# A change to a kernel

A Trainium2 kernel in raw Bass. Each change is traced through the code before it is run; then its result is given, and at the end why.

## The inputs

From the reference program:

~~~python
D_MODEL = 1024
BATCH = 1
SEQ = 256
DEPTH = 1
POOL_GROUPS = 4
POOL_WINDOWS = (2, 4, 8, 16)
POOL_GROUP_W = 128
POOL_W = POOL_GROUPS * POOL_GROUP_W
POOL_OUT_GROUP_W = D_MODEL // POOL_GROUPS
ATTN_HEADS = 16
HEAD_DIM = 64
ATTN_W = ATTN_HEADS * HEAD_DIM
Q_BLOCK = 128
N_BRANCH = 2
IN_W = POOL_W + 3 * ATTN_W + ATTN_HEADS + N_BRANCH * D_MODEL
PEER_HEADS = 8
N_KEYS = 128
N_EXPERTS = N_KEYS * N_KEYS
PEER_HALF = 128
PEER_KEY_DIM = 2 * PEER_HALF
PEER_TOPK = 16
TOK_CHUNK = 128
N_MOD = 6
EPS = 1e-6
NEG_INF = -1e30
SB_HEADS = 8
DIL_GROUPS = ((128, 1), (512, 4), (2048, 16))
DIL_HEADS_PER_GROUP = 4
N_DIL_GROUPS = len(DIL_GROUPS)
DIL_HEADS = DIL_HEADS_PER_GROUP * N_DIL_GROUPS
SB_WIDTH = SB_HEADS * HEAD_DIM
DIL_WIDTH = DIL_HEADS * HEAD_DIM
DIL_OUT_WIDTH = DIL_HEADS_PER_GROUP * HEAD_DIM
IN_COLS = 3 * SB_WIDTH + 3 * DIL_WIDTH + 2 * D_MODEL
ROPE_THETA = 10000.0
PEER_NKEYS = 128
PEER_EXPERTS = PEER_NKEYS * PEER_NKEYS
PEER_QDIM = 256
def setup_inputs(seed=0):
    out = dict(first_inputs(seed))
    for name, value in second_inputs(seed + 1).items():
        if name != "x":
            out[name + "_2"] = value
    return out
def setup_inputs(seed=0):
    import zlib
    import numpy as np
    out = dict(_drawn_inputs(seed))
    spreads = {}
    factors = {'norm1_g': 4.337,
     'pool_scale': 5.406,
     'norm2_g': 3.634,
     'b_ada_2': 6.018,
     'g_mix_2': 8.0,
     'g_ffn_2': 6.372,
     'g_final_2': 2.834}
    for name, (base, spread) in spreads.items():
        noise = np.random.default_rng([zlib.crc32(name.encode()), seed]).standard_normal(out[name].shape)
        drawn = base * np.exp(spread * noise) if base else spread * noise
        out[name] = __import__('jax').numpy.asarray(drawn.astype(out[name].dtype))
    for name, factor in factors.items():
        out[name] = (out[name] * factor).astype(out[name].dtype)
    return out
~~~

## The kernel

This version passes the check below. Parts that the changes do not touch are left out, as marked.

~~~python
from contextlib import ExitStack
import concourse.bass as bass
from concourse import mybir
F32 = mybir.dt.float32
U32 = mybir.dt.uint32
F32R = mybir.dt.float32r
ALU = mybir.AluOpType
ACT = mybir.ActivationFunctionType
AX = mybir.AxisListType.X
S = 256
D = 1024
KT = 8
# ... lines 13 to 19 left out
JG = 84
# ... lines 21 to 32 left out
PAIR0 = [sum(PAIRS[:i]) for i in range(16)]
N_PAIR = sum(PAIRS)
K_ID, K_ONE, K_IOTA, N_KC = 0, 128, 256, 384
K_P1 = 384
K_TRIF, K_ZERO, K_CAUS, K_BAND, K_SEL, K_FORM, N_P1 = 0, 512, 640, 768, 2816, 2824, 2828
K_P2 = K_P1 + N_P1
K_SM01, K_SNEG, K_TRII, K_PERM, K_COS, K_SIN, K_DIL, N_P2 = 0, 128, 256, 384, 512, 768, 1024, 2176
N_CONST = K_P2 + N_P2
W_POOLIN, W_F, W_Q, W_K, W_VV, W_GATE, W_OUT, W_WQ, W_U, W_V = 0, 4, 5, 13, 21, 29, 45, 53, 69, 197
# ... lines 42 to 47 stand in the diff
    DOT_AT.setdefault(46 + 2 * _m if _m < EARLY else JG - 1 + (_m - EARLY) * (NK - JG + 1) // (GK - EARLY), []).append(_m)
SUM_AT = {}
for _m in range(GK, N_GATHER):
    SUM_AT.setdefault(4 + (_m - GK) * 119 // GK, []).append(_m)
GELU_AT = 2
SQRT_AT = 14
RAW = [j >= JG - 1 or j in (5, 12, 19, 26, 33, 40) or j in range(45, 69, 2) or j in (71, 74, 77, 80) for j in range(NK)]
RAW_TILE = [any(RAW[j] and n == w + j for w in (W_U, W2_U) for j in range(NK)) for n in range(N_TILES)]
SPLIT = [RAW_TILE[:n + 1].count(False) for n in range(N_TILES)]
MODS = [0, 4, 1, 5, 2, 6, 3, 7] + list(range(8, 24))
N_START = 8
N_ROWS = 12
# ... lines 60 to 72 stand in the diff
    for j in range(NK):
        at = []
        for k in range(KT):
            if j >= JG:
                ks += 1
            if ks * NQ // (KT * (NK - 1 - JG)) > slots and slots <= NQ:
                at.append(k)
                slots += 1
        out.append(at)
    return out
SLOTS = u_slots()
SLOT0 = [sum(len(a) for a in SLOTS[:j]) for j in range(NK + 1)]
def gated_before(j):
    return max(SLOT0[j + 1] - 1, 0)
CHOICE = [80, 55] * 16 + [110, 150] + [105] * 8 + [55, 120] + [125, 125, 60, 125, 150, 125, 90] + [125, 125, 60, 125, 150, 125]
CHOSEN = {len(CHOICE) * o + 43: o for o in range(2)}
# ... lines 89 to 95 stand in the diff
            count += 1
        turns.append(count)
    return turns
TURNS = choice_turns()
def choose_steps(j):
    return TURNS[j]
WIDE = [not RAW[j] for j in range(NK)]
N_STEP = len(CHOICE)
def turn_of(step):
    return next(j for j in range(NK) if sum(TURNS[:j + 1]) > step)
PAIRED = [[turn_of(N_STEP * a + 31), min(turn_of(N_STEP * a + 34), JG - 2)] for a in range(2)]
EQUALS = [[turn_of(N_STEP * a + 43), min(turn_of(N_STEP * a + N_STEP - 1) + 1, JG - 2)] for a in range(2)]
POOL_ADDS = [WIDE[j] and not any(w[0] <= j <= w[1] for w in PAIRED + EQUALS) for j in range(NK)]
def added(blk, j):
    by = [WIDE[i] and POOL_ADDS[i] == POOL_ADDS[j] for i in range(NK)]
    return blk * sum(by) + sum(by[:j + 1])
def parted(blk, j):
    return blk * sum(WIDE) + sum(WIDE[:j + 1])
# ... lines 114 to 129 left out
    for blk in range(2):
# ... lines 131 to 145 left out
PLACE = {what: f for f, what in enumerate(PLAN)}
# ... lines 147 to 156 left out
SLOT_PLAN = slot_plan()
def times_done(blk, j):
    per = [gated_before(i) > 0 for i in range(NK)]
    return blk * sum(per) + sum(per[:j + 1])
# ... lines 161 to 165 left out
PART0 = [sum(len(parts_of(i)) for i in range(s)) for s in range(5)]
class Own:
    def __init__(self, e, sem):
        self.e, self.sem, self.n = e, sem, 0
# ... lines 170 to 179 left out
def two_block_kernel(nc, smalls, consts, fg1, fg2, cr1, cr2, x, wm1, wr1, win1, wf, wpool, wout1, wq1, sk1, u1, ur1, v1,
                     wr2, win2, wsb, wdil, wout2, wq2, sk2, u2, ur2, v2, out):
    with ExitStack() as ctx:
        def sb(name, shape, dt=F32):
            return ctx.enter_context(nc.sbuf_tensor(name, shape, dt))
        def sem(name):
            return ctx.enter_context(nc.semaphore(name))
# ... lines 187 to 194 left out
        KC = sb("KC", [128, N_KC])
        MC = sb("MC", [128, 96])
        GS = sb("GS", [128, 32])
        ST = sb("ST", [128, 48])
# ... lines 199 to 204 left out
        PB = [ctx.enter_context(nc.psum_tensor(f"PB{i}", [128, 512], F32)) for i in range(8)]
        s_small, s_x, s_kc, s_band = sem("s_small"), sem("s_x"), sem("s_kc"), sem("s_band")
        s_c2, s_wb, s_wd, s_out = sem("s_c2"), sem("s_wb"), sem("s_wd"), sem("s_out")
        s_fg = [sem("s_fg1"), sem("s_fg2")]
        s_slot = [sem(f"s_slot{i}") for i in range(NSLOT + N_MORE)]
        s_hi, s_lo, s_used = sem("s_hi"), sem("s_lo"), sem("s_used")
        s_pn = sem("s_pn")
        s_mdv = sem("s_mdv")
        s_silu, s_cond, s_mpe, s_mev, s_mcol, s_mod = sem("s_silu"), sem("s_cond"), sem("s_mpe"), sem("s_mev"), sem("s_mcol"), sem("s_mod")
        s_first = [sem(f"s_first{i}") for i in range(N_START)]
        s_chunk = [sem("s_chunk0"), sem("s_chunk1"), sem("s_chunk2")]
# ... lines 216 to 222 stand in the diff
        s_tr, s_gs, s_hv, s_hh, s_hl = sem("s_tr"), sem("s_gs"), sem("s_hv"), sem("s_hh"), sem("s_hl")
        s_dg, s_bp, s_bc, s_up, s_xu = sem("s_dg"), sem("s_bp"), sem("s_bc"), sem("s_up"), sem("s_xu")
        s_zv, s_za, s_fl, s_fo, s_zp = sem("s_zv"), sem("s_za"), sem("s_fl"), sem("s_fo"), sem("s_zp")
        s_pool, s_ro, s_form, s_hfree = sem("s_pool"), sem("s_ro"), sem("s_form"), sem("s_hfree")
        s_sc, s_nm, s_ex, s_sd = sem("s_sc"), sem("s_nm"), sem("s_ex"), sem("s_sd")
        s_tp, s_pt, s_pv, s_sg, s_y, s_ob = sem("s_tp"), sem("s_pt"), sem("s_pv"), sem("s_sg"), sem("s_y"), sem("s_ob")
        s_ev, s_ea, s_z, s_l1, s_lg, s_z2, s_az, s_be = (
            sem("s_ev"), sem("s_ea"), sem("s_z"), sem("s_l1"), sem("s_lg"), sem("s_z2"), sem("s_az"), sem("s_be"))
        s_raw, s_rot, s_rope, s_ps, s_os = sem("s_raw"), sem("s_rot"), sem("s_rope"), sem("s_ps"), sem("s_os")
        s_vs, s_vd = sem("s_vs"), sem("s_vd")
        s_br, s_bt, s_mt = sem("s_br"), sem("s_bt"), sem("s_mt")
# ... lines 234 to 259 left out
        ident = KC[:, K_ID:K_ID + 128]
        ones = KC[:, K_ONE:K_ONE + 128]
# ... lines 262 to 270 left out
        CRX = ar(15360, D)
# ... lines 272 to 345 left out
        def landed(e, what):
            s, _, count = SLOT_PLAN[PLACE[what]]
            e.wait_ge(s_slot[s], 16 * count)
# ... lines 349 to 356 left out
        def row_chunk(g):
            if g < 24:
                return ROWS1[:, ROW_SLOT[g], :, :]
            if g >= 24 + N_EARLY + N_MID:
                return ar(0, 2, D)
            return ROWS2[:, NEXT_SLOT[g], :, :] if g < 24 + N_EARLY else ROWS3[:, ROW_SLOT[g], :, :]
        def nth(g):
            return g if g < N_START else g - N_ROWS
        def chunk_landed(g):
            if g < N_START:
                return s_first[g], 16
            if 20 <= g < 24:
                return s_first[g - 20], 32
            if g >= 24 + N_EARLY + N_MID:
                return s_last, 16 * (g - 23 - N_EARLY - N_MID)
# ... lines 372 to 378 stand in the diff
            return PB[b], o, MR0[:, g, :] if g < N_START else MR4[:, g - 20, :]
        def chunk_source(g):
            return wm1[nth(g)].rearrange("u p (k n) -> p u k n", k=4)
        def dense(m):
            return HX[:, m, :].rearrange("p (s n) -> p s n", s=2)[:, :, 0:T]
        def both_parts(b):
            return PB[b][:, 0:2 * T].rearrange("p (s n) -> p s n", s=2)
        def row_source(g):
            return wr1[g - N_START] if g < 24 else wr2[g - 24]
        def sync_program(e):
# ... lines 389 to 394 left out
            def first_chunks(g0):
                for g in range(g0, g0 + 4):
                    e.dma_start(chunk(g), chunk_source(g)).then_inc(chunk_landed(g)[0], 16)
            first_chunks(0)
            for f, (kind, i) in enumerate(PLAN):
# ... lines 400 to 421 left out
                if (kind, i) == ("w", W_VV):
                    e.wait_ge(s_zp, 5)
                    e.dma_start(CRX, cr2).then_inc(s_crx, 16)
# ... lines 425 to 437 left out
                    e.dma_start(C2, consts[:, K_P2:K_P2 + N_P2]).then_inc(s_c2, 16)
                if (kind, i) == ("w", W2_GATE + 4):
                    e.wait_ge(s_ps, 4)
                    e.dma_start(WB, wsb.rearrange("(k p) n -> p k n", p=128)).then_inc(s_wb, 16)
                    e.wait_ge(s_rope, 6)
                    e.dma_start(WD, wdil.rearrange("(k p) n -> p k n", p=128)).then_inc(s_wd, 16)
            for a in range(2):
                e.wait_ge(s_fin, a + 1)
                e.dma_start(out.rearrange("(a p) d -> a p d", p=128)[a], OUT[:, a, :]).then_inc(s_out, 16)
            e.wait_ge(s_out, 32)
        def tensor_program(e):
            def busy(b, n):
                for _ in range(n):
                    e.matmul(PB[b][:, 0:128], ident, ones, start=True, stop=True)
            def three(o, ah, al, bh, bl, start, stop):
                e.matmul(o, ah, bh, start=start, stop=False)
                e.matmul(o, ah, bl, start=False, stop=False)
                return e.matmul(o, al, bh, start=False, stop=stop)
            def half(b, j, n, h0=None):
                wh, wl = (t.rearrange("p (k n) -> p k n", k=KT) for t in (hi(n), lo(n)))
                tile_ready(e, n)
                for k in range(KT):
                    if h0 is not None and k % 2 == 0:
                        e.wait_ge(s_hl, h0 + k // 2 + 1)
                    r = three(PB[b][:, 256 * j:256 * j + 256], wh[:, k, :], wl[:, k, :], HH[:, k, :], HL[:, k, :],
                              k == 0, k == KT - 1)
                r.then_inc(s_used, 1)
            def rows_half(bs, u, n, h0=None, step=2):
                wh, wl = (t.rearrange("p (k n) -> p k n", k=4) for t in (hi(n), lo(n)))
                tile_ready(e, n)
                for a, b in enumerate(bs):
                    tok = slice(128 * a, 128 * a + 128)
                    for k in range(4):
                        kk = 4 * u + k
                        if h0 is not None and kk % step == 0:
                            e.wait_ge(s_hl, h0 + kk // step + 1)
                        r = three(PB[b][:, 0:256], HH[:, kk, tok], HL[:, kk, tok], wh[:, k, :], wl[:, k, :],
                                  kk == 0, kk == KT - 1)
# ... lines 476 to 478 left out
            def columns(g):
                m = MODS[g]
                rows = chunk_sums(g)[2]
# ... lines 482 to 484 left out
                for j in range(2):
                    r = e.matmul(PB[0][:, 2 * m + j:2 * m + j + 1], rows[:, 128 * j:128 * j + 128], ones[:, 0:1],
                                 start=True, stop=True)
                r.then_inc(s_mcol, 1)
            def mod_chunk(g):
                w = chunk(g)
                ps, o, _ = chunk_sums(g)
                e.wait_ge(*chunk_landed(g))
# ... lines 493 to 504 left out
            def transposed(i):
                for a in range(2):
                    e.wait_ge(s_xa if a else s_xn, i + 1)
                    for k in range(KT):
                        o = 256 * (k // 4) + 128 * a
                        r = e.transpose(PB[4 + k % 4][:, o:o + 128], XN[:, a, 128 * k:128 * k + 128], ident)
                    r.then_inc(s_tr, 1)
                if i in (2, 3):
                    busy(3, 8)
            def bcast(i0, banks):
                for h in range(2):
                    b = banks[h]
                    for k in range(4):
                        kk = 4 * h + k
                        e.wait_ge(s_dg, 8 * i0 + kk + 1)
                        r = e.matmul(PB[b][:, 128 * k:128 * k + 128], ones, (DIAG if i0 else DIAG0)[kk], start=True,
                                     stop=True)
                        r.then_inc(s_bp, 1)
            def pool_in(c, u):
                n = W_POOLIN + 2 * u + c
                wh, wl = (t.rearrange("p (k n) -> p k n", k=4) for t in (hi(n), lo(n)))
                tile_ready(e, n)
                for a in range(2):
# ... lines 528 to 533 stand in the diff
                                  wl[:, k, :], (a, kk) == (0, 0), (a, kk) == (1, KT - 1))
                r.then_inc(s_used, 1)
            mod_chunk(0)
            mod_chunk(1)
            e.wait_ge(s_kc, 16)
# ... lines 539 to 544 stand in the diff
            columns(3)
            mod_chunk(4)
            pool_in(0, 0)
            mod_chunk(5)
            columns(4)
            columns(5)
            mod_chunk(6)
            pool_in(1, 0)
# ... lines 553 to 625 left out
            def weights(p):
                for m in range(2):
# ... lines 628 to 633 left out
                    for n in range(3):
                        r = e.transpose(PB[3 + m][:, 128 * n:128 * n + 128], sS[:, h % 6, 128 * n:128 * n + 128], ident)
# ... lines 636 to 697 left out
            def rows_out(c, u):
# ... lines 699 to 701 left out
                for a, b in enumerate(bs):
                    tok = slice(128 * a, 128 * a + 128)
                    for k in range(4):
                        kk = 4 * u + k
                        e.wait_ge(s_hl, 4 + kk + 1)
                        r = three(PB[b][:, 0:256], HH[:, kk, tok], HL[:, kk, tok], wh[:, k, :], wl[:, k, :],
                                  kk == 0, kk == KT - 1)
# ... lines 709 to 713 left out
            for c, u in OUT_ORDER:
                if (c, u) == (2, 0):
                    e.wait_ge(s_ob, 8)
                    e.wait_ge(s_sg, 8)
                if (c, u) == (3, 0):
                    e.wait_ge(s_up, 1)
                rows_out(c, u)
            for g in range(20, 24):
# ... lines 722 to 732 stand in the diff
            busy(6, 3)
# ... lines 734 to 739 stand in the diff
                for k in range(KT):
                    if k:
                        e.matmul(PB[b][:, 0:256], wl[:, k, :], HH[:, k, :], start=False, stop=False)
                    r = e.matmul(PB[b][:, :], wh[:, k, :], HX[:, k, :], start=k == 0, stop=k == KT - 1)
                    if k == 0:
                        e.matmul(PB[b][:, 0:256], wl[:, k, :], HH[:, k, :], start=False, stop=False)
                r.then_inc(s_used, 1)
            def peer(blk, n_q, n_u, n_v, h0):
# ... lines 748 to 764 left out
                for c in range(8):
                    if c < 3:
                        half(1 + c, 0, n_q + 2 * c, h0 if c == 0 else None)
                        half(1 + c, 1, n_q + 2 * c + 1)
                        if c == 0:
                            for k in range(KT):
                                r = e.transpose(PB[4 + k // 4][0:SP, 128 * (k % 4):128 * (k % 4) + 128], HT[:, k, T:S],
                                                ident)
# ... lines 773 to 793 left out
                for j in range(NK):
# ... lines 795 to 815 left out
                    for k in range(KT):
                        due = k in SLOTS[j]
                        if due or k == KT - 1 or (j, k) in ((JG - 1, 3), (NK - 1, 3)):
# ... lines 819 to 833 left out
                        if (j, k) == (JG - 1, 3):
                            e.wait_ge(s_top, 8 * blk + 8)
                            e.wait_ge(s_gi, 2 * blk + 2)
                            for s in range(3):
                                for a in range(2):
                                    r = e.transpose(PB[4 + s][:, 128 * a:128 * a + 128], GI[:, s, a, :], ident)
# ... lines 840 to 850 left out
                busy(0, 3)
                e.wait_ge(s_gm, NQ * (blk + 1))
                busy(0, 3)
# ... lines 854 to 865 left out
                def back(h):
                    for a in range(2):
                        for q in range(4):
                            e.wait_ge(s_yt, 8 * blk + 4 * h + q + 1)
                            r = e.transpose(PB[2 * h + a][:, 128 * q:128 * q + 128],
                                            YT[:, 4 * h + q, 128 * a:128 * a + 128], ident)
# ... lines 872 to 892 left out
            for n in range(1, 5):
                e.wait_ge(s_tx, n)
                busy(7, 3)
                e.wait_ge(s_tg, n)
                busy(7, 3)
            e.wait_ge(s_sq, 17)
            busy(7, 2)
            e.wait_ge(s_ms, 4)
            busy(7, 1)
            e.wait_ge(s_rt, 4)
            busy(7, 1)
            e.wait_ge(s_inv, 3)
            busy(7, 3)
# ... lines 906 to 922 left out
            def rows_both(b, u, n):
                wh, wl = (t.rearrange("p (k n) -> p k n", k=4) for t in (hi(n), lo(n)))
                tile_ready(e, n)
                for a in range(2):
                    tok = slice(128 * a, 128 * a + 128)
                    for k in range(4):
                        kk = 4 * u + k
                        r = three(PB[b][:, 256 * a:256 * a + 256], HH[:, kk, tok], HL[:, kk, tok], wh[:, k, :], wl[:, k, :],
                                  (a, kk) == (0, 0), (a, kk) == (1, KT - 1))
# ... lines 932 to 962 left out
            for c in range(3):
# ... lines 964 to 972 left out
                if c == 0:
                    e.wait_ge(s_lg, 6)
                    for h in range(8):
                        e.matmul(z0(h), triI, Lm0[:, pos(h), :], start=False, stop=False, skip_group_check=True)
                        e.matmul(z0(h)[:, 128:256], ones, Lm1[:, pos(h), :], start=False, stop=True, skip_group_check=True)
# ... lines 978 to 1024 left out
            def dilated_weights(s, which):
                for i in which:
# ... lines 1027 to 1031 left out
                    for n in range(3):
                        o = 384 * part + 128 * n
                        r = e.transpose(PB[3 + t % 2][:, 128 * n:128 * n + 128], sD[:, 2 * (s % 2) + m, o:o + 128], ident)
                    r.then_inc(s_tp, 1)
            def dilated_values(s):
# ... lines 1037 to 1041 left out
                for t in range(n):
                    g, kk = t // (1 + a), t % (1 + a)
                    for m in range(2):
                        h = 4 * g + 2 * P + m
                        r = e.matmul(PB[5][64 * m:64 * m + 64, 128 * a:128 * a + 128], vdN[:, kk, 64 * h:64 * h + 64],
# ... lines 1047 to 1071 left out
            dilated_values(3)
            branch_s(1)
            branch_s(2)
            e.wait_ge(s_os, 6)
            e.wait_ge(s_wd, 16)
            for k in range(3):
                branch_d(k)
            e.wait_ge(s_sg, 16)
# ... lines 1080 to 1085 stand in the diff
                if c:
                    e.wait_ge(s_up, 8 + (1, 3, 5)[c - 1])
                for u in range(2):
                    rows_half(bs, u, W2_OUT + 2 * c + u, 20 if c == 0 else None, 1)
            busy(7, 3)
            for n in (15, 16):
                e.wait_ge(s_xu, n)
                busy(7, 2)
            e.wait_ge(s_sq, 25)
            busy(7, 1)
            e.wait_ge(s_rt, 5)
            busy(7, 1)
            e.wait_ge(s_inv, 4)
            busy(7, 3)
            transposed(3)
            peer(1, W2_WQ, W2_U, W2_V, 28)
        def scalar_program(e):
            own = Own(e, s_a)
            filled = 0
            def fill(k, n=NW):
                nonlocal filled
                while filled < min(k + n, N_TILES):
# ... lines 1108 to 1114 left out
                    e.activation(hi(t), raw(("w", t), words(t)), ACT.Copy).then_inc(s_hi, 1)
            def copy(dst, src, done):
                e.activation(dst, src, ACT.Copy).then_inc(done, 1)
            def square(src, a, c, w, second=False):
                o = 8 + 8 * second + 4 * a + c
                junk = ar(21760 if second else 19712, 2, D)[:, a, w * c:w * c + w]
                return e.activation(junk, src, ACT.Square, accum_out=ST[:, o:o + 1])
# ... lines 1122 to 1124 left out
            def sqrt_table():
                e.activation(ST[:, 47:48], ones[:, 0:1], ACT.Sqrt)
            def norm_part(i, kp, mo, sh, gs):
                k = 2 * kp + 1
                e.wait_ge(s_tr, 2 * i + 2)
                e.wait_ge(s_gs, i + 4 if i else kp + 1)
                n = own.mark(e.activation(HT[:, k, :], PB[4 + k % 4][:, 256 * (k // 4):256 * (k // 4) + 256], ACT.Identity,
                                          bias=MC[:, mo + sh + k:mo + sh + k + 1], scale=GS[:, gs + k:gs + k + 1]))
                own.done(n)
                e.wait_ge(s_hv, 4 * i + kp + 1)
                e.activation(HH[:, 2 * kp:2 * kp + 2, :], HT[:, 2 * kp:2 * kp + 2, :], ACT.Copy).then_inc(s_hh, 1)
            def norm_mod(i, mo, sh, gs):
                own_h = [0] * 4
                def turned(kp):
                    k = 2 * kp + 1
                    own_h[kp] = own.mark(e.activation(
                        HT[:, k, :], PB[4 + k % 4][:, 256 * (k // 4):256 * (k // 4) + 256], ACT.Identity,
                        bias=MC[:, mo + sh + k:mo + sh + k + 1], scale=GS[:, gs + k:gs + k + 1]))
                def high(kp):
                    own.done(own_h[kp])
                    e.wait_ge(s_hv, 4 * i + kp + 1)
# ... lines 1146 to 1159 stand in the diff
            def chunk_out(g):
                ps, o, rows = chunk_sums(g)
                e.wait_ge(s_mpe, nth(g if g < N_START else g | 1) + 1)
                if g == 20:
                    e.wait_ge(s_hl, 12)
                copy(rows, ps[:, o:o + 256], s_mev)
            def chunk_in(g):
                e.dma_start(chunk(g), chunk_source(g)).then_inc(chunk_landed(g)[0], 16)
            def rows_in(g, done=0):
                if done:
                    e.wait_ge(s_mr, done)
                e.dma_start(row_chunk(g), row_source(g)).then_inc(chunk_landed(g)[0], 16)
# ... lines 1172 to 1206 left out
            e.activation(uT[:, :, 256:512], pair(2), ACT.Copy).then_inc(s_za, 2)
# ... lines 1208 to 1218 left out
            for h in range(2):
                e.wait_ge(s_pool, h + 1)
                e.activation(poT[:, 2 * h:2 * h + 2, :], pair(3 + h), ACT.Copy).then_inc(s_ro, 1)
# ... lines 1222 to 1234 left out
            def y_high(p):
# ... lines 1236 to 1240 left out
                e.activation(HH[:, p, :], yT[:, p, :], ACT.Copy).then_inc(s_hh, 1)
            for i in range(10):
                n = W_VV + 2 * i
                fill(n)
                if i < 8:
                    for m in range(2):
# ... lines 1247 to 1249 left out
                        for a, (s0, w) in enumerate(((0, 128), (128, 256))):
                            r = e.activation(sS[:, si, s0:s0 + w], sS[:, si, s0:s0 + w], ACT.Exp,
                                             bias=SX[:, 2, si, a:a + 1], accum_out=SX[:, 1, si, a:a + 1])
# ... lines 1253 to 1286 left out
            chunk_in(22)
            chunk_in(23)
            def out_proj(n0, x0):
                for c in range(4):
                    fill(n0 + 2 * c)
                    fill(n0 + 2 * c + 1)
                    if c == 0:
                        sqrt_table()
# ... lines 1295 to 1313 stand in the diff
                        square(X[:, a, 256 * c:256 * c + 256], a, c, 256).then_inc(s_sq, 1)
            root(1)
            scaled(XN, X, 1, 31)
            for g in range(20, 24):
                chunk_out(g)
# ... lines 1319 to 1324 stand in the diff
                        fill(n_q + 2 * c)
                        fill(n_q + 2 * c + 1)
                    if c == 0:
                        for h in range(2):
                            e.wait_ge(s_hr, 2 * blk + h + 1)
                            copy(HROW[0:SP, 512 * h:512 * h + 512], PB[4 + h][0:SP, :], s_hc)
                    if c == 1:
                        e.wait_ge(s_used, n_q + 2 * c + 2)
                        copy(qP[:, 2 * c:2 * c + 2, :], pair(1 + c % 3), s_qa)
                    if c >= 3:
                        for t in (2 * c, 2 * c + 1):
# ... lines 1336 to 1343 stand in the diff
                    nonlocal q_next
                    q = q_next
                    q_next += 1
                    i = q % 2
                    e.wait_ge(s_git, 3 * blk + 2)
                    if q >= 2:
                        e.wait_ge(s_gp, NQ * blk + q - 1)
                    for t in range(4):
# ... lines 1352 to 1355 left out
                def stage(n):
                    if n >= 4:
                        e.wait_ge(s_used, n_v + n - 3)
                    e.activation(HH[:, n % 4, 0:T], PG[:, V_ORDER[n], :], ACT.Copy).then_inc(s_ah, 1)
# ... lines 1360 to 1365 left out
                for j in range(NK):
                    if j and WIDE[j - 1]:
                        e.wait_ge(s_used, n_u + j)
                        b = 1 + (7 + j) % 3
                        if POOL_ADDS[j - 1]:
                            e.activation(PG[:, j - 1:j + 3:3, :], PB[b][:, 0:2 * T].rearrange("p (s n) -> p s n", s=2),
                                         ACT.Copy).then_inc(s_part, 1)
# ... lines 1373 to 1375 left out
                    if 2 <= j < JG and WIDE[j - 2]:
                        summed(j - 2)
                    if 1 <= j < JG and RAW[j - 1]:
                        unsplit(j - 1)
                    if j == JG - 1 and WIDE[j - 1]:
# ... lines 1381 to 1388 left out
                    if j == JG - 1:
# ... lines 1390 to 1393 left out
                    if j < JG - 1:
# ... lines 1395 to 1403 left out
                    if j >= JG - 1:
# ... lines 1405 to 1417 left out
                for n in range(NK - NW):
                    stage(n + 2)
                    fill(n_v + n)
                    if blk == 0 and n == 12:
                        e.wait_ge(s_cr, 32)
                        e.activation(CR[1], CR[1], ACT.Silu).then_inc(s_silu, 1)
# ... lines 1424 to 1430 left out
                for c in range(KT):
                    e.wait_ge(s_fp, 8 * blk + c + 1)
                    e.wait_ge(s_mod, 10 if blk else 7)
                    e.activation(YT[:, c, :], PB[c][:, T:T + S], ACT.Copy, scale=gate[:, c:c + 1]).then_inc(s_yp, 1)
# ... lines 1435 to 1442 left out
            peer(0, W_WQ, W_U, W_V, ACT.Gelu, MC[:, 40:48])
# ... lines 1444 to 1466 left out
            for c in range(3):
# ... lines 1468 to 1471 left out
                e.activation(qdT[:, 2 * c:2 * c + 2, :], pair(6 + c % 2), ACT.Copy, scale=0.125).then_inc(s_raw, 1)
# ... lines 1473 to 1490 left out
            for c in range(3):
# ... lines 1492 to 1496 left out
                for i in range(max(3 * c - 3, 0), 3 * c):
# ... lines 1498 to 1500 left out
                    if i < 4:
                        n = own.mark(e.activation(dst[:, :, 128:256], bank_z(i)[:, :, 128:256], ACT.Copy))
# ... lines 1503 to 1514 left out
            for i in range(8):
                s, u = i // 2, 2 * i + 1
                fill(W2_GATE + 2 * i)
                if i % 2 == 0:
                    for m in range(2):
                        si, L = 2 * (s % 2) + m, 384 * (1 + half_rows(s))
                        e.wait_ge(s_nm, 16 + 2 * s + m + 1)
                        e.activation(sD[:, si, 0:L], sD[:, si, 0:L], ACT.Exp, bias=ST[:, 16 + 2 * si:17 + 2 * si],
                                     accum_out=ST[:, 24 + 2 * si:25 + 2 * si]).then_inc(s_ex, 1)
                else:
                    dilated_turned(s, range(2))
# ... lines 1526 to 1532 stand in the diff
            fill(W2_GATE + 16)
            e.wait_ge(s_used, W2_OUT)
            for k in range(KT):
                e.wait_ge(s_mt, k + 1)
                e.activation(HH[:, k:k + 1, :], mT[:, k:k + 1, :], ACT.Copy).then_inc(s_hh, 1)
            bcast(1, (0, 6))
            out_proj(W2_OUT, 8)
# ... lines 1540 to 1542 left out
            peer(1, W2_WQ, W2_U, W2_V, ACT.Gelu_apprx_tanh, MC[:, 88:96])
            for a in range(2):
                root(5 + a, a, a + 1)
        def vector_program(e):
# ... lines 1547 to 1560 left out
                return e.tensor_scalar(dst[:, a, :], src[:, a, :], ST[:, col:col + 1], None, ALU.mult)
            def add_bias(mo, b_col, c0, c1):
                e.tensor_tensor(MC[:, mo + c0:mo + c1], PB[0][:, c0:c1], SM[:, b_col + c0:b_col + c1], ALU.add).then_inc(s_mod, 1)
            def add_rows(c0, c1, b_col, n):
                e.tensor_tensor(MC[:, c0:c1], MC[:, c0:c1], SM[:, b_col:b_col + c1 - c0], ALU.add).then_inc(s_mod, n)
            def row_sum(g, j):
                w, c = row_chunk(g)[:, j, :], 2 * g + j
                if j == 0:
# ... lines 1569 to 1576 stand in the diff
                    r.then_inc(s_mr if g < 24 else s_mdv, 1)
            row_next = [0]
            def row_sums(n):
                for _ in range(n):
                    row_sum(N_START + row_next[0] // 2, row_next[0] % 2)
                    row_next[0] += 1
            def conditions(c_col):
                e.wait_ge(s_small, 16)
# ... lines 1585 to 1607 left out
            def norm_mod(i, mo, sh, g_col, gs, h0, mod):
                if i:
                    e.wait_ge(s_mod, mod)
                    e.scalar_tensor_tensor(out=GS[:, gs:gs + 8], in0=MC[:, mo + sh + 8:mo + sh + 16], scalar=1.0,
                                           in1=SM[:, g_col:g_col + 8], op0=ALU.add, op1=ALU.mult).then_inc(s_gs, 1)
                def turned(kp):
                    k = 2 * kp
                    o = 256 * (k // 4)
                    e.tensor_scalar(HT[:, k, :], PB[4 + k % 4][:, o:o + 256], GS[:, gs + k:gs + k + 1],
                                    MC[:, mo + sh + k:mo + sh + k + 1], ALU.mult, ALU.add).then_inc(s_hv, 1)
                def low(kp):
                    ks = slice(2 * kp, 2 * kp + 2)
                    e.wait_ge(s_hh, h0 + kp + 1)
                    e.tensor_tensor(HL[:, ks, :], HT[:, ks, :], HH[:, ks, :].bitcast(F32), ALU.subtract).then_inc(s_hl, 1)
                if i:
                    e.wait_ge(s_tr, 2 * i + 2)
                    e.wait_ge(s_gs, i + 4)
                    turned(0)
                    turned(1)
                    low(0)
                    turned(2)
                    low(1)
                    turned(3)
# ... lines 1631 to 1633 left out
                for kp in range(4):
                    k = 2 * kp
                    both = (slice(k, k + 2), slice(8 + k, 10 + k))
                    e.wait_ge(s_mcol, k + 2)
                    for cs in both:
                        r = e.tensor_tensor(MC[:, cs], PB[0][:, cs], SM[:, C_B1 + cs.start:C_B1 + cs.stop], ALU.add)
                    r.then_inc(s_mod, 1)
                    e.wait_ge(s_mod, kp + 1)
                    e.scalar_tensor_tensor(out=GS[:, k:k + 2], in0=MC[:, both[1]], scalar=1.0,
                                           in1=SM[:, g_col + k:g_col + k + 2], op0=ALU.add, op1=ALU.mult).then_inc(s_gs, 1)
                    e.wait_ge(s_tr, 2)
                    e.wait_ge(s_gs, kp + 1)
                    turned(kp)
                    low(kp)
                    if kp < 3:
                        fill(0, kp + 1)
            def bcast(i0, col):
                if i0:
                    e.wait_ge(s_bp, 8 * i0)
                for kk in range(8):
                    e.tensor_scalar((DIAG if i0 else DIAG0)[kk], ident, col[:, kk:kk + 1], None, ALU.mult).then_inc(s_dg, 1)
# ... lines 1655 to 1664 left out
            e.tensor_reduce(SEL[:, :], ident.rearrange("p (g t) -> p t g", t=SP), AX, ALU.add).then_inc(s_sel, 1)
# ... lines 1666 to 1731 left out
            for i in range(10):
# ... lines 1733 to 1767 left out
                if i == 8:
                    e.wait_ge(s_mod, 5)
                    bcast(0, MC[:, 16:24])
# ... lines 1771 to 1787 left out
            def update(c, bs, pn, used, x0, bc):
                cs = slice(256 * c, 256 * c + 256)
                for a, b in enumerate(bs):
# ... lines 1791 to 1795 left out
                    if x0 + 2 * c + a >= 2:
                        e.wait_ge(s_xu, x0 + 2 * c + a - 1)
                    e.tensor_tensor(UP[:, a, :], PB[b][:, 0:256], BC[:, cs], ALU.mult).then_inc(s_up, 1)
                    e.wait_ge(s_up, x0 + 2 * c + a + 1)
                    e.tensor_tensor(X[:, a, cs], X[:, a, cs], UP[:, a, :], ALU.add).then_inc(s_xu, 1)
# ... lines 1801 to 1917 left out
            def peer(blk, n_q, n_u, n_v, gate):
                for c in range(8):
                    if c < 3:
                        fill(n_q + 2 * c)
                        fill(n_q + 2 * c + 1)
                    if c in (0, 2):
                        e.wait_ge(s_used, n_q + 2 * c + 2)
                        copy(qP[:, 2 * c:2 * c + 2, :], pair(1 + c % 3), s_qv)
                    if c >= 3:
                        for t in (2 * c, 2 * c + 1):
                            fill(n_q + t)
# ... lines 1929 to 1936 stand in the diff
                    if q >= 2:
                        e.wait_ge(s_gp, NQ * blk + q - 1)
                    for t in range(4):
                        c = 4 * q + t
                        r = e.tensor_scalar(OH[:, i, 1, t, :], iota, GIT[:, 2, c:c + 1], GIT[:, 0, c:c + 1],
                                            ALU.is_equal, ALU.mult)
                    r.then_inc(s_ov, 1)
                def gated(q, n):
# ... lines 1945 to 1981 left out
                for j in range(NK):
                    if j and WIDE[j - 1] and not POOL_ADDS[j - 1]:
                        e.wait_ge(s_part, parted(blk, j - 1))
                        e.tensor_tensor(PG[:, j - 1, :], PB[1 + (7 + j) % 3][:, 0:T], PG[:, j - 1, :],
                                        ALU.add).then_inc(s_sum, 1)
                    if j >= JG - 1:
                        fill(n_u + j)
# ... lines 1989 to 1994 stand in the diff
                    if j == JG - 1:
                        for _ in steps:
                            pass
                        own.done(own.n)
                        chosen(blk)
                        e.wait_ge(s_git, 3 * blk + 3)
                        one_hots(0)
# ... lines 2002 to 2015 left out
                    for m in DOT_AT.get(j, ()):
                        gathered(m)
                e.wait_ge(s_used, n_v)
                e.wait_ge(s_act, NK * blk + NK)
                e.wait_ge(s_gm, NQ * (blk + 1))
                e.wait_ge(s_tm, times_done(blk, NK - 1))
                for n in range(NK - NW):
# ... lines 2023 to 2030 stand in the diff
                stage(NK - 1)
                fill(n_v + NK - NW)
                def moved(i):
                    a, cs = i % 2, slice(512 * (i // 2), 512 * (i // 2) + 512)
                    e.wait_ge(s_xt, 4 * blk + i + 1)
                    e.tensor_tensor(X[:, a, cs], PB[i][:, :], X[:, a, cs], ALU.add).then_inc(s_tx, 1)
                def gained(i):
# ... lines 2038 to 2057 left out
            peer(0, W_WQ, W_U, W_V, MC[:, 40:48])
# ... lines 2059 to 2080 left out
            late_next = [24 + N_EARLY]
            def late_sums():
                for j in range(2):
                    row_sum(late_next[0], j)
# ... lines 2085 to 2193 left out
                        si = 2 * (s % 2) + m
                        e.wait_ge(s_ex, 16 + 2 * s + m + 1)
                        soft_div(si, [sD[:, si, 0:384 * (1 + a)]])
                fill(W2_GATE + 2 * i + 1)
                late_sums()
                if i == 4:
                    e.wait_ge(s_pv, 10)
                    copy(oD[:, 0, :], PB[5][:, 0:256], s_os)
# ... lines 2202 to 2208 stand in the diff
            e.wait_ge(s_sg, 16)
            for k in range(KT):
                b = BRANCH[k]
                e.wait_ge(s_br, k + 1)
                e.tensor_tensor(mT[:, k, :], PB[b][:, 0:256], gsT[:, k, :], ALU.mult).then_inc(s_bt, 1)
                e.tensor_tensor(gdT[:, k, :], PB[b][:, 256:512], gdT[:, k, :], ALU.mult).then_inc(s_bt, 1)
                e.wait_ge(s_bt, 2 * k + 2)
                e.tensor_tensor(mT[:, k, :], mT[:, k, :], gdT[:, k, :], ALU.add).then_inc(s_mt, 1)
# ... lines 2217 to 2226 left out
            peer(1, W2_WQ, W2_U, W2_V, MC[:, 88:96])
# ... lines 2228 to 2231 left out
        def gpsimd_program(e):
            def peer(blk, ur, v):
# ... lines 2234 to 2248 left out
                def beside(o, j0, j1):
                    for j in range(j0, j1):
# ... lines 2251 to 2253 left out
                        if o:
                            gathers(N_BUF + sum(len(DOT_AT.get(i, ())) for i in range(j + 1)))
# ... lines 2256 to 2286 left out
                                r.then_inc(s_em, 1)
                    if o == 0:
                        e.wait_ge(s_pk, blk + 1)
                        for g in range(128 // SP):
                            e.dma_start(SPX[SP * g:SP * g + SP, :, :], PK[128 - SP:128, g, :, :]).then_inc(s_sx, 16)
                        e.wait_ge(s_sx, 16 * (128 // SP) * (blk + 1))
                        gathers(N_BUF)
                gathers(N_GATHER)
# ... lines 2295 to 2328 stand in the diff
        with nc.Block() as block:
            block.sync(sync_program)
            block.tensor(tensor_program)
            block.scalar(scalar_program)
            block.vector(vector_program)
            block.gpsimd(gpsimd_program)
def constants():
    import numpy as np
# ... lines 2337 to 2379 left out
def kernel(**inputs):
# ... lines 2381 to 2394 left out
    def rows(w):
# ... lines 2396 to 2404 left out
    arrays = {
# ... lines 2406 to 2409 left out
        "wm1": halves(i["w_mod"][0])[[0, 4, 1, 5, 2, 6, 3, 7, 20, 21, 22, 23]], "wr1": rows(i["w_mod"][0][:, 2048:5120]),
# ... lines 2411 to 2416 left out
        "wr2": rows(i["w_ada_2"][0]),
# ... lines 2418 to 2433 left out
~~~

## The check

Each version is built for the chip and then run in the instruction-level simulator with its race detector on. The run must end, and the outputs must be finite and agree with the reference within bounds. A version can fail by a data race, a semaphore race, a deadlock, NaN or inf, wrong values, a read of memory that it has not written, or a refusal by the build. The simulator fills memory that was never written with NaN and refuses most reads of bytes that still belong to an earlier tile.

## Change 1, to the kernel above

~~~diff
--- before.py
+++ after.py
@@ -42,6 +42,10 @@
 W2_Q, W2_K, W2_QD, W2_VS, W2_KD, W2_VD, W2_GATE, W2_OUT, W2_WQ, W2_U, W2_V = (
     325, 329, 333, 339, 343, 349, 355, 371, 379, 395, 523)
 N_TILES = 651
+N_EARLY = 8
+N_MID = 8
+NEXT_SLOT = {24: 1, 25: 2, 26: 0, 27: 3, 28: 0, 29: 1, 30: 2, 31: 3}
+ROW_AT = {1 + 3 * i: (28 + i // 2, i % 2) for i in range(8)}
 EARLY = 12
 DOT_AT = {}
 for _m in range(GK):
@@ -60,13 +64,6 @@
 ROW_SLOT = {N_START + i: i % 3 if i < 11 else 0 for i in range(N_ROWS)}
 ROW_SLOT.update({24 + i: i % 2 for i in range(24)})
 ROW_LAND = {g: sum(ROW_SLOT[h] == s for h in ROW_SLOT if h <= g) for g, s in ROW_SLOT.items()}
-N_EARLY = 8
-N_MID = 8
-N_PROD = 4
-NEXT_SLOT = {24: 1, 25: 2, 26: 1, 27: 2, 28: 0, 29: 3, 30: 1, 31: 2}
-NEXT_LAND = {g: sum(NEXT_SLOT[h] == NEXT_SLOT[g] for h in NEXT_SLOT if h <= g) for g in NEXT_SLOT}
-def summed_before(g):
-    return g - 24 - N_PROD
 OUT_ORDER = [(0, 0), (1, 0), (0, 1), (1, 1), (2, 0), (2, 1), (3, 0), (3, 1)]
 def u_slots():
     out, ks, slots = [], 0, 0
@@ -89,7 +86,8 @@
 def choice_turns():
     work, turns, n, total = CHOICE * 2, [], 0, 0
     for j in range(NK):
-        share, count = sum(work) * min(j + 1, JG - 2) / (JG - 2), 0
+        rows = 130 * sum(i <= j for i in ROW_AT)
+        share, count = (sum(work) + 130 * len(ROW_AT)) * min(j + 1, JG - 2) / (JG - 2) - rows, 0
         while n < len(work) and total + work[n] <= share + 1e-6:
             total += work[n]
             n += 1
@@ -216,7 +214,6 @@
         s_late, s_last = [sem("s_late0"), sem("s_late1")], sem("s_last")
         s_cr, s_mr = sem("s_cr"), sem("s_mr")
         s_crx, s_next = sem("s_crx"), [sem(f"s_next{i}") for i in range(4)]
-        s_prod, s_msum = sem("s_prod"), sem("s_msum")
         s_sq, s_ms, s_rt, s_xn = sem("s_sq"), sem("s_ms"), sem("s_rt"), sem("s_xn")
         s_xa = sem("s_xa")
         s_inv = sem("s_inv")
@@ -372,7 +369,7 @@
             if g >= 24 + N_EARLY:
                 return s_late[ROW_SLOT[g]], 16 * ((g - 24 - N_EARLY) // 2 + 1)
             if g >= 24:
-                return s_next[NEXT_SLOT[g]], 16 * NEXT_LAND[g]
+                return s_next[NEXT_SLOT[g]], 16 * (1 + g // 28)
             return s_chunk[ROW_SLOT[g]], 16 * ROW_LAND[g]
         def chunk_sums(g):
             b, o = (1 + g % 3, 0) if g < 4 else (3, 0) if g < N_START else (2 + (g - 20) // 2, 256 * (g % 2))
@@ -528,6 +525,8 @@
                     tok = slice(128 * a, 128 * a + 128)
                     for k in range(4):
                         kk = 4 * u + k
+                        if (c, a) == (0, 0) and kk in (2, 4):
+                            busy(2 if kk == 2 else 3, 4)
                         if kk % 2 == 0:
                             e.wait_ge(s_hl, kk // 2 + 1)
                         r = three(PB[1 + c][:, 256 * a:256 * a + 256], HH[:, kk, tok], HL[:, kk, tok], wh[:, k, :],
@@ -539,6 +538,7 @@
             columns(0)
             columns(1)
             transposed(0)
+            busy(3, 10)
             mod_chunk(2)
             mod_chunk(3)
             columns(2)
@@ -722,11 +722,12 @@
                 mod_chunk(g)
             e.wait_ge(s_xu, 6)
             busy(6, 3)
-            for n in (7, 8):
-                e.wait_ge(s_xu, n)
-                busy(6, 2)
+            e.wait_ge(s_xu, 7)
+            busy(6, 3)
+            e.wait_ge(s_xu, 8)
+            busy(6, 4)
             e.wait_ge(s_sq, 9)
-            busy(6, 1)
+            busy(6, 2)
             e.wait_ge(s_rt, 2)
             busy(6, 1)
             e.wait_ge(s_inv, 2)
@@ -734,6 +735,7 @@
             transposed(1)
             for g in range(20, 24):
                 columns(g)
+            busy(3, 3)
             def whole(b, n):
                 wh, wl = (t.rearrange("p (k n) -> p k n", k=KT) for t in (hi(n), lo(n)))
                 tile_ready(e, n)
@@ -1080,6 +1082,9 @@
             for k in range(3, KT):
                 branch_s(k)
                 branch_d(k)
+            for n in (14, 15):
+                e.wait_ge(s_bt, n)
+                busy(1, 3)
             e.wait_ge(s_bt, 16)
             bcast(1, (0, 6))
             for c, bs in enumerate([(1, 2), (3, 1), (2, 3), (1, 2)]):
@@ -1146,14 +1151,9 @@
                     e.activation(HH[:, 2 * kp:2 * kp + 2, :], HT[:, 2 * kp:2 * kp + 2, :], ACT.Copy).then_inc(s_hh, 1)
                 e.wait_ge(s_tr, 2 * i + 2)
                 e.wait_ge(s_gs, i + 4)
-                turned(0)
-                turned(1)
-                high(0)
-                turned(2)
-                high(1)
-                turned(3)
-                high(2)
-                high(3)
+                for kp in range(4):
+                    turned(kp)
+                    high(kp)
             def scaled(dst, src, i, col):
                 e.wait_ge(s_inv, i + 1)
                 e.activation(dst[:, 1, :], src[:, 1, :], ACT.Copy, scale=ST[:, col:col + 1]).then_inc(s_xa, 1)
@@ -1295,19 +1295,9 @@
                     for a in range(2):
                         e.wait_ge(s_xu, x0 + 2 * c + a + 1)
                         square(X[:, a, 256 * c:256 * c + 256], a, c, 256).then_inc(s_sq, 1)
-            e.wait_ge(s_crx, 16)
-            e.activation(CRX, CRX, ACT.Silu).then_inc(s_silu, 1)
             sqrt_table()
-            def product_sum(g):
-                e.wait_ge(s_prod, g - 23)
-                for j in range(2):
-                    w, c = row_chunk(g)[:, j, :], 2 * g + j
-                    r = e.activation(w, w, ACT.Copy, accum_out=MC[:, c:c + 1])
-                r.then_inc(s_msum, 1)
             for i, (c, u) in enumerate(OUT_ORDER):
                 fill(W_OUT + i + 1, NW if i < 7 else 2)
-                if i in (5, 6):
-                    product_sum(19 + i)
                 if u:
                     for a in range(2):
                         e.wait_ge(s_xu, 2 * c + a + 1)
@@ -1319,6 +1309,8 @@
             norm_mod(1, 0, 24, 8)
             fill(W_WQ)
             fill(W_WQ + 1)
+            e.wait_ge(s_crx, 16)
+            e.activation(CRX, CRX, ACT.Silu).then_inc(s_silu, 1)
             def peer(blk, n_q, n_u, n_v, gelu, gate):
                 for c in range(8):
                     if c < 3:
@@ -1336,8 +1328,6 @@
                             fill(n_q + t)
                             e.wait_ge(s_used, n_q + t + 1)
                             copy(qP[:, t, :], PB[1 + t % 3][:, 256:512], s_qc)
-                            if blk == 0 and t in (6, 8):
-                                product_sum(23 + t // 2)
                 step = 0
                 q_next = 0
                 def one_hots():
@@ -1526,7 +1516,7 @@
                 fill(W2_GATE + u)
                 if i % 2:
                     e.wait_ge(s_used, W2_GATE + u + 1)
-                    e.wait_ge(s_mdv, summed_before(24 + N_EARLY + N_MID))
+                    e.wait_ge(s_mdv, N_EARLY + N_MID)
                     for p, dst in ((i - 1, gsT), (i, gdT)):
                         e.activation(dst[:, i - 1:i + 1, :], pair(6 + p % 2), ACT.Sigmoid).then_inc(s_sg, 1)
                     dilated_turned(s, range(2, len(parts_of(s))))
@@ -1569,8 +1559,8 @@
                     e.wait_ge(*chunk_landed(g))
                 if (g, j) == (N_START, 0):
                     e.wait_ge(s_cr, 16)
-                if (g, j) in ((24 + N_PROD, 0), (24 + N_EARLY, 0)):
-                    e.wait_ge(s_silu, 1 if g < 24 + N_EARLY else 2)
+                if (g, j) in ((24, 0), (24 + N_EARLY, 0)):
+                    e.wait_ge(s_silu, 1 if g == 24 else 2)
                 by = CRX if 24 <= g < 24 + N_EARLY else CR[g // 24]
                 r = e.tensor_tensor_reduce(w, w, by, 1.0, 0.0, ALU.mult, ALU.add, MC[:, c:c + 1])
                 if j:
@@ -1929,8 +1919,8 @@
                             e.wait_ge(s_qc, 10 * blk + t - 5)
                             e.tensor_tensor(qP[:, t, :], PB[1 + t % 3][:, 0:256], qP[:, t, :], ALU.add).then_inc(s_qv, 1)
                             if blk == 0 and t in (7, 9, 11, 13):
-                                row_sum(28 + (t - 7) // 2, 0)
-                                row_sum(28 + (t - 7) // 2, 1)
+                                row_sum(24 + (t - 7) // 2, 0)
+                                row_sum(24 + (t - 7) // 2, 1)
                 steps = choose(blk)
                 def one_hots(q):
                     i = q % 2
@@ -1989,6 +1979,8 @@
                     if blk == 0 and j == 16:
                         e.wait_ge(s_mcol, nth(24))
                         add_bias(0, C_B1, 40, 48)
+                    if blk == 0 and j in ROW_AT:
+                        row_sum(*ROW_AT[j])
                     for _ in range(choose_steps(j)):
                         next(steps, None)
                     fill(n_u + j)
@@ -2023,8 +2015,7 @@
                     stage(n + 2)
                     fill(n_v + n)
                     if blk == 0 and n == 12:
-                        e.wait_ge(s_mdv, N_EARLY - N_PROD)
-                        e.wait_ge(s_msum, N_PROD)
+                        e.wait_ge(s_mdv, N_EARLY)
                         add_rows(48, 48 + 2 * N_EARLY, C_B2, 2)
                     for m in SUM_AT.get(n, ()):
                         gathered(m)
@@ -2202,7 +2193,7 @@
             e.wait_ge(s_pv, 12)
             copy(oD[:, 1, :], PB[5][:, 0:256], s_os)
             fill(W2_GATE + 16)
-            e.wait_ge(s_mdv, summed_before(48))
+            e.wait_ge(s_mdv, 24)
             add_rows(48 + 2 * N_EARLY, 96, C_B2 + 2 * N_EARLY, 1)
             e.wait_ge(s_mod, 10)
             bcast(1, MC[:, 64:72])
@@ -2295,34 +2286,20 @@
             e.wait_ge(s_y, 8)
             def load(g):
                 e.dma_start(row_chunk(g), row_source(g)).then_inc(chunk_landed(g)[0], 16)
-            def products(g):
-                e.wait_ge(*chunk_landed(g))
-                for j in range(2):
-                    w = row_chunk(g)[:, j, :]
-                    r = e.tensor_tensor(w, w, CRX, ALU.mult)
-                r.then_inc(s_prod, 1)
             load(24)
             load(25)
-            e.wait_ge(s_silu, 1)
-            products(24)
-            products(25)
-            for g in (26, 27):
-                e.wait_ge(s_msum, g - 25)
-                load(g)
-            products(26)
-            products(27)
             e.wait_ge(s_mcol, nth(24))
-            load(28)
-            load(29)
-            for g in (30, 31):
-                e.wait_ge(s_msum, g - 27)
+            load(26)
+            load(27)
+            for g, done in ((29, 1), (30, 2), (28, 3), (31, 4)):
+                e.wait_ge(s_mdv, done)
                 load(g)
             peer(0, ur1, v1)
             for g in range(24 + N_EARLY, 48):
                 if g < 24 + N_EARLY + N_MID:
-                    e.wait_ge(s_mdv, summed_before(max(24 + N_EARLY, g - 1)))
+                    e.wait_ge(s_mdv, max(N_EARLY, g - 25))
                 else:
-                    e.wait_ge(s_mdv, summed_before(g))
+                    e.wait_ge(s_mdv, g - 24)
                     e.wait_ge(s_ps, 4)
                 e.dma_start(row_chunk(g), row_source(g)).then_inc(chunk_landed(g)[0], 16)
             peer(1, ur2, v2)
~~~

### Trace

1. The diff, hunk by hunk.
 - Constants: N_PROD, NEXT_LAND and summed_before go; NEXT_SLOT changes; ROW_AT is new.
 - choice_turns: reserves 130 for each row sum in ROW_AT.
 - s_prod and s_msum go; chunk_landed counts `16 * (1 + g // 28)`.
 - Tensor: new `busy` matmuls on banks 2 and 3 in pool_in, bank 3 after transposed(0), more on bank 6, bank 3 after columns(20..23), bank 1 before `s_bt, 16`.
 - Scalar: norm_mod reordered; CRX Silu moved later; product_sum removed; the sigmoid wait becomes 16.
 - Vector: row_sum(24..27) in the query loop, 28..31 at ROW_AT turns; s_mdv waits become 8 and 24.
 - Pool: products removed, loads reordered, late waits rewritten.

2. Slots of ROWS2. Slot 0 takes 26 then 28, slot 1 takes 24 then 29, slot 2 takes 25 then 30, slot 3 takes 27 then 31. `16 * (1 + g // 28)` gives 16 for 24..27 and 32 for 28..31, which matches first and second use. The second loads wait for s_mdv: 29 at 1 (24 summed), 30 at 2 (25), 28 at 3 (26), 31 at 4 (27). Each overwritten slot has been summed. Two increments of one s_next are never in flight together, because the second DMA is issued after the vector engine passed the wait for the first. This respects the Trainium skill's DMA page, which wants the full 16 of one DMA before another shares its semaphore.

3. First access to slots 0 and 3. Formerly 28 (slot 0) and 29 (slot 3) were loaded after `e.wait_ge(s_mcol, nth(24))`, i.e. 12. Now 26 and 27 are loaded after the same wait. Slots 1 and 2 keep 24 and 25 after `s_y, 8`. Whatever lay under those bytes before is released at the same points.

4. Can the loads and sums lock up? Vector does row_sum(24) at t=7, 25 at 9, 26 at 11, 27 at 13, then (28,0) at j=1, (28,1) at 4, (29,0) at 7, ..., (31,1) at 22. Pool issues 31 after s_mdv 4, reached at t=13, before pool's peer(0). Sum 24 needs s_silu 1; the scalar engine now does that Silu just before its own peer, before any query copy. s_crx is fed by sync at W_VV after `s_zp, 5`, long before. The chain goes one way only.

5. s_mdv totals. row_sum increments it once per g at j=1 of the pair: 8 after chunk 31, 24 after chunk 47. `e.wait_ge(s_mdv, N_EARLY)` at n=12 needs 8, done at j=22. Old summed_before(40) was 12 with four products counted elsewhere; now 16. Late loads: max(8, g-25) equals the old max(32, g-1) less 24; for g=40 the wait is 16. The final wait of 24 replaces 20. Every one is shifted by the four chunks that moved to the vector engine.

6. s_silu. CRX gives 1, CR[1] at n=12 gives 2. Sum 24 waits 1, sum 32 waits 2; sums 25..31 follow 24 in program order. product_sum wrote MC columns 48..55 from the scalar engine; those columns now come from vector, and add_rows waits on the vector increments before reading them.

7. Does CRX, at arena words 15360 to 16383, live long enough? It is now read until j=22 rather than t=13, and ROWS2 likewise. The `square` junk areas start at 19712 and 21760, clear of CRX. The remaining arena map and the base of ROWS2 are left out, so overlap with a buffer written in turns 0..22 cannot be tested. The gather buffers get data only after choice o=0, whose steps follow j=22 on vector. Nothing printed writes into CRX in that span.

8. choice_turns. CHOICE sums to 4945 over 57 steps; doubled 9890, plus 1040 gives 10930, over 82 turns 133.3 each. First trip: share 133.3, one step of 80. j=1: 266.6 - 130 = 136.6, so the 55 step follows. Half 0 ends when 133.3(j+1) - 1040 reaches 4945: j+1 = 45, j=44, still before the first DOT at j=46. At j=81 the share is 9890, so all 114 steps run before JG-1 = 83. Step 43 falls at j=33. PAIRED and EQUALS are recomputed from the same TURNS, and POOL_ADDS is taken from them by every engine shown. No wait seems pushed past its producer.

9. pool_in busy. At kk=2 of (c,a)=(0,0), u=0, bank 2 is written. Bank 2 held chunk 1's sums; columns(1) came earlier and consumes the rows copied from it, with its waits in left-out lines. pool_in(1,0), the next owner of bank 2, comes later and starts fresh. At kk=4, u=1, bank 3 is written, the bank of chunks 4..7. Could chunk 7 still be unread? That call waits for s_hl 4 at kk=6, which vector gives only after `s_mcol` reaches 8, i.e. columns(0..7). Tensor matmuls run in program order, so columns(7) precedes this call, or the passing code would hang. Chunk 7's copy is therefore complete.

10. busy(3,10) after transposed(0): chunks 0 and 1 use banks 1 and 2, and chunk 2 begins bank 3 afterwards. busy(3,3) after columns(20..23): bank 3 held chunks 22 and 23, whose rows columns(22) and (23) have just read; half(3) starts bank 3 anew. Bank 6 already carried busy work at the same place.

11. busy(1,3) at s_bt 14 and 15. s_bt 14 means branches 0..6 are read; branch 7's bank is still being read. Is BRANCH[7] bank 1? BRANCH is left out. If it were, the skill's PSUM page says the two engines would collide. Every other bank-1 owner among the branches is finished at 14, and out_proj starts bank 1 soon after. The printed lines show no conflict.

12. Scalar norm_mod: ACT turned(0), high(0) needs s_hv 1; vector gives 1 and 2 before low(0). ACT high(1) needs 2, given. high(2) needs 3, given after low(0) with s_hh 1. high(3) needs 4, given after low(1) with s_hh 2. No cycle. ACT reads banks 5 and 7, vector 4 and 6. `own.done` still orders HT.

13. Weighing: the counts, slot reuse and order all close. The riskiest new access is busy on bank 1 while branch 7 is read, with its bank unseen, then the longer life of CRX and ROWS2. The riskiest one that can be tested, bank 3 inside pool_in, is closed by the `s_mcol` dependence of s_hl. The forecast is a pass.

Verdict before the run: it passes the check (chance of passing: 77 in 100).

### Result

The version passed the check. It also gave the right result on a Trainium2 chip.

## Why change 1 passed

A near version failed with a data race:

~~~text
PsumBankConflict: PSUM bank conflict (core 0): DVE READ(PB0) and the earlier PE WRITE(PB0) both use PSUM bank 0, partitions 0-31, and nothing orders them: the earlier instruction is PE instruction #37 and engine DVE is only synchronized with PE instructions through #20.
Prior Instruction I-1450 :  PE Matmult out=[dt.float32@PB0_set+128:[[512, 128], [1, 128]]] in=[dt.float32@KC_set+128:[[384, 128], [1, 128]], dt.float32@KC_set:[[384, 128], [1, 128]]] start_tensor_calc=True stop_tensor_calc=True tile_size=(128, 128) tile_position=(0, 0) 
[cut]
~~~

From that version to this one:

~~~diff
--- before.py
+++ after.py
@@ -444,7 +444,7 @@
             e.wait_ge(s_out, 32)
         def tensor_program(e):
-            def busy(b, n, o=0):
+            def busy(b, n):
                 for _ in range(n):
-                    e.matmul(PB[b][:, o:o + 128], ident, ones, start=True, stop=True)
+                    e.matmul(PB[b][:, 0:128], ident, ones, start=True, stop=True)
             def three(o, ah, al, bh, bl, start, stop):
                 e.matmul(o, ah, bh, start=start, stop=False)
@@ -527,5 +527,5 @@
                         kk = 4 * u + k
                         if (c, a) == (0, 0) and kk in (2, 4):
-                            busy(0, 4, 128)
+                            busy(2 if kk == 2 else 3, 4)
                         if kk % 2 == 0:
                             e.wait_ge(s_hl, kk // 2 + 1)
@@ -539,5 +539,5 @@
             columns(1)
             transposed(0)
-            busy(0, 10, 128)
+            busy(3, 10)
             mod_chunk(2)
             mod_chunk(3)
~~~

The easiest place to break was the bank given to the new `busy` matmuls at the start. While they run, vector's `norm_mod` reads `PB[0][:, cs]` after only `e.wait_ge(s_mcol, k + 2)`, which orders it behind `columns`, not behind later matmuls.

The near version used `busy(0, 10, 128)` and `busy(0, 4, 128)`. Its message names a PE write at `PB0_set+128` and a DVE read of PB0, with DVE synchronized only through PE #20 while the write is #37. The part of the message that is shown does not print the read's line. It is likely the first bias add, against the `busy` that follows `transposed(0)`. Columns from 128 did not help, because the rule, stated by the message and by the Trainium skill's PSUM page, goes by bank and quadrant, not by address.

Here `busy(3, 10)` runs before `mod_chunk(2)` first fills bank 3. `busy(2 if kk == 2 else 3, 4)` hits bank 2 after `columns(1)`, which needs chunk 1's sums copied out (its wait is left out). It hits bank 3 only in the `u` = 1 call. That call waits for `s_hl` 4 at `kk` = 6, so for `s_mcol` 8, so `columns(7)` precedes it on the tensor queue. No engine is then reading those banks.

The trace in hindsight. The forecast was right. Steps 9 and 10 decided it: they name the readers of banks 2 and 3 and place `columns(1)` and `columns(7)` ahead of the `busy` calls. One clause of step 7 is false: the steps of choice `o` = 0 do not follow `j` = 22, since by step 8 and `choice_turns` they begin at `j` = 0; the end of that half, at `j` = 44, comes after `j` = 22, and that end is what the argument needs. Recounts agree: 4945 per half, 10930 in all, half 0 ending at `j` = 44, step 43 at `j` = 33, `s_mdv` 8, 16 and 24.

Steps 9, 7 and 11 rested on left-out lines: the waits inside `columns`, the arena map and `BRANCH`. The result settles for the simulator that `busy(1, 3)` met no conflict and that `CRX` and `ROWS2` live long enough. The correct chip run agrees on the values. Step 13 ranked bank 1 and `CRX` above the bank choice that the near version shows to be the sharp one.

To carry over. When filler matmuls are added to a tensor program, check for each one which engine may still be reading that whole PSUM bank and what orders that read, since disjoint columns of one bank still conflict.
